# A change to a kernel

A Trainium2 kernel in Tile. Each change is traced through the code before it is run; then its result is given, and at the end why.

## The inputs

From the reference program:

~~~python
D_MODEL = 1024
BATCH = 1
SEQ = 2048
DEPTH = 2
GRID_W = 64
CTX_LEN = 256
N_MIXERS = 2
BLK = 128
WINDOW = 128
ROPE_BASE = 10000.0
EPS = 1e-6
NEG_INF = -1e30
A_HEADS = 16
A_KV_HEADS = 4
A_GROUP = A_HEADS // A_KV_HEADS
A_HEAD_DIM = 64
A_WIDTH = A_HEADS * A_HEAD_DIM
A_KV_WIDTH = A_KV_HEADS * A_HEAD_DIM
A_IN = A_WIDTH + 2 * A_KV_WIDTH + A_WIDTH
B_HEADS = 16
B_NOPE = 64
B_ROPE = 32
B_V = 64
B_Q_RANK = 256
B_KV_RANK = 128
B_WIDTH = B_HEADS * B_V
B_IN = B_Q_RANK + B_KV_RANK + B_ROPE + B_WIDTH
kernel_name = "hybrid_swa_sink_mla_dit_prefix"
_drawn_inputs = setup_inputs
def setup_inputs(seed: int = 0) -> dict:
    key = jax.random.key(seed)
    ks = jax.random.split(key, 24)
    f = jnp.float32
    D = D_MODEL
    def w(k, shape, fan_in):
        return jax.random.normal(k, shape, f) * fan_in ** -0.5
    def gain(k, n):
        return 1.0 + 0.02 * jax.random.normal(k, (n,), f)
    return {
        "x": jax.random.normal(ks[0], (BATCH, SEQ, D), f),
        "c": jax.random.normal(ks[1], (BATCH, D), f),
        "ctx": jax.random.normal(ks[2], (BATCH, CTX_LEN, D), f),
        "c_ctx": jax.random.normal(ks[3], (D,), f),
        "norm_g_0": gain(ks[4], D),
        "ada_w_0": w(ks[5], (D, 3 * D), D),
        "ada_b_0": 0.02 * jax.random.normal(ks[6], (3 * D,), f),
        "a_w_in_0": w(ks[7], (D, A_IN), D),
        "a_sinks_0": 0.5 * jax.random.normal(ks[8], (A_HEADS,), f),
        "a_w_o_0": w(ks[9], (A_WIDTH, D), A_WIDTH),
        "norm_g_1": gain(ks[10], D),
        "ada_w_1": w(ks[11], (D, 3 * D), D),
        "ada_b_1": 0.02 * jax.random.normal(ks[12], (3 * D,), f),
        "b_w_in_1": w(ks[13], (D, B_IN), D),
        "b_q_norm_1": gain(ks[14], B_Q_RANK),
        "b_w_uq_1": w(ks[15], (B_Q_RANK, B_HEADS * (B_NOPE + B_ROPE)), B_Q_RANK),
        "b_kv_norm_1": gain(ks[16], B_KV_RANK),
        "b_w_ukv_1": w(ks[17], (B_KV_RANK, B_HEADS * (B_NOPE + B_V)), B_KV_RANK),
        "b_w_o_1": w(ks[18], (B_WIDTH, D), B_WIDTH),
        "final_g": gain(ks[19], D),
    }
def setup_inputs(seed=0):
    import zlib
    import numpy as np
    out = dict(_drawn_inputs(seed))
    spreads = {}
    factors = {'norm_g_0': 8.0,
     'ada_b_0': 3.583,
     'a_sinks_0': 8.0,
     'norm_g_1': 8.0,
     'ada_b_1': 4.819,
     'b_q_norm_1': 8.0,
     'b_kv_norm_1': 8.0,
     'final_g': 2.824}
    for name, (base, spread) in spreads.items():
        noise = np.random.default_rng([zlib.crc32(name.encode()), seed]).standard_normal(out[name].shape)
        drawn = base * np.exp(spread * noise) if base else spread * noise
        out[name] = __import__('jax').numpy.asarray(drawn.astype(out[name].dtype))
    for name, factor in factors.items():
        out[name] = (out[name] * factor).astype(out[name].dtype)
    return out
~~~

## The kernel

This version passes the check below. Parts that the changes do not touch are left out, as marked.

~~~python
from contextlib import ExitStack
import concourse.bass as bass
import concourse.tile as tile
from concourse import mybir
from concourse.masks import make_identity
from concourse._compat import with_exitstack
F32 = mybir.dt.float32
F32R = mybir.dt.float32r
F16 = mybir.dt.float16
AF = mybir.ActivationFunctionType
ALU = mybir.AluOpType
AX = mybir.AxisListType
PSUM = bass.MemoryType.PSUM
DRAM = bass.MemoryType.DRAM
D = 1024
KT = 8
S = 2048
C = 256
T = S + C
NT = T // 128
NC_ = C // 128
EPS = 1e-6
PS = 15.0 * 0.6931471805599453
ET = mybir.EngineType
ORDERED = {ET.PE, ET.Activation, ET.DVE, ET.Pool}
# ... lines 26 to 32 stand in the diff
    def dma(out, in_):
        f = [a.bitcast(F32) if a.dtype == F32R else a for a in (out, in_)]
        nc.sync.dma_start(out=f[0], in_=f[1])
    def mk(name, bufs=1, side="left", space=None):
        return tc.alloc_tile_pool(name=name, bufs=bufs, side=side, reuse_waits="tile",
                                  **({} if space is None else dict(space=space)))
    def close(*pools):
        for p in pools:
            p.release()
    const = ctx.enter_context(tc.tile_pool(name="const", bufs=1))
    dram = ctx.enter_context(tc.tile_pool(name="dram", bufs=1, space=DRAM))
    def dtile(name, shape, dt=F32):
        return dram.tile(shape, dt, name=name, tag=name)
    ident = const.tile([128, 128], F32, name="ident", tag="ident")
    make_identity(nc, ident)
    mhalf = const.tile([128, 1], F32, name="mhalf", tag="mhalf")
# ... lines 49 to 55 stand in the diff
    x1_d = [dtile(f"x1d{t}", [128, D]) for t in range(NT)]
    qb_d = [[dtile(f"qbd{g}_{i}", [96, 4, 256]) for i in range(4)] for g in range(8)]
    krh_d = dtile("krhd", [32, T], F32R)
    krl_d = dtile("krld", [32, T], F32R)
    gb_d = [dtile(f"gbd{g}", [128, 8, 256]) for g in range(8)]
    ob_d = [dtile(f"obd{i}", [128, 8, 512]) for i in range(4)]
    def tok_src(t):
        return ctxt[0, t * 128:(t + 1) * 128, :] if t < NC_ else x[0, (t - NC_) * 128:(t - NC_ + 1) * 128, :]
    def rstd(pool, ss, n, name):
        ms = pool.tile([128, 1], F32, name=name + "m", tag=name + "m")
        V.tensor_scalar(out=ms, in0=ss, scalar1=1.0 / n, scalar2=EPS, op0=ALU.mult, op1=ALU.add)
        r0 = pool.tile([128, 1], F32, name=name + "r", tag=name + "r")
        G.tensor_tensor(out=r0, in0=ms, in1=mhalf, op=ALU.pow)
        t = pool.tile([128, 1], F32, name=name + "t", tag=name + "t")
        V.tensor_tensor(out=t, in0=r0, in1=r0, op=ALU.mult)
        V.tensor_tensor(out=t, in0=t, in1=ms, op=ALU.mult)
        V.tensor_scalar(out=t, in0=t, scalar1=-0.5, scalar2=1.5, op0=ALU.mult, op1=ALU.add)
        V.tensor_tensor(out=t, in0=t, in1=r0, op=ALU.mult)
        return t
    def split_w(raw, h, l):
# ... lines 76 to 109 stand in the diff
            t = pool.tile([128, D], F32, name=f"ab{i}", tag=f"ab{i}", bufs=1)
            dma(out=t, in_=ada_d[layer][s, i].partition_broadcast(128))
            res.append(t)
        return res
    def norm_mod_T(pool, small, ps, xt, Abc, Bbc, hH, hL, js, early=False):
        ss = small.tile([128, 1], F32, name="ss", tag="ss")
        hm = pool.tile([128, D], F32, name="hm", tag="hm")
        sq = hH[:, :, js] if early else hm.rearrange("p (k c) -> p k c", c=128)
        A.activation(out=sq, in_=xt.rearrange("p (k c) -> p k c", c=128), func=AF.Square, accum_out=ss)
        r = rstd(small, ss, D, "rs")
        V.scalar_tensor_tensor(out=hm, in0=xt, scalar=r, in1=Abc, op0=ALU.mult, op1=ALU.mult)
        V.tensor_tensor(out=hm, in0=hm, in1=Bbc, op=ALU.add)
        for u in range(2):
            p = ps.tile([128, 4, 128], F32, name="pt", tag="pt")
            for j in range(4):
                k = 4 * u + j
                PE.transpose(out=p[:, j, :], in_=hm[:, k * 128:(k + 1) * 128], identity=ident)
            us = slice(4 * u, 4 * u + 4)
            A.copy(out=hH[:, us, js], in_=p)
            V.tensor_tensor(out=hL[:, us, js], in0=p, in1=hH[:, us, js].bitcast(F32), op=ALU.subtract)
    work_1 = mk("a1k", 2)
# ... lines 131 to 175 stand in the diff
        V.tensor_reduce(out=m[:, 0:1], in_=vmx[:, 0], axis=AX.X, op=ALU.max)
# ... lines 177 to 307 stand in the diff
        for nh in range(2):
            ns = slice(nh * 512, (nh + 1) * 512)
            p = ps.tile([128, 512], F32, name="py", tag="py")
            for k in range(KT):
                PE.matmul(p, ogH[:, k, :], wH[:, k, ns], start=(k == 0), stop=False)
                PE.matmul(p, ogH[:, k, :], wL[:, k, ns], start=False, stop=False)
                PE.matmul(p, ogL[:, k, :], wH[:, k, ns], start=False, stop=(k == KT - 1))
# ... lines 315 to 323 left out
        dma(out=kc[:, kv], in_=kk_d[kv, :, :, 0:C])
    sink = w0p_2.tile([128, 16], F32, name="sink", tag="sink")
    dma(out=sink, in_=a_sinks.partition_broadcast(128))
    sink8 = w0p_2.tile([128, 16], F32, name="sink8", tag="sink8")
    V.tensor_scalar(out=sink8, in0=sink, scalar1=8.0, scalar2=None, op0=ALU.mult)
    msk = w0p_2.tile([128, 384], F32, name="msk", tag="msk")
    dma(out=msk, in_=mask)
    vals = {}
    def load_v(t):
        raw = kvp_2.tile([128, 4, 64], F32, name="vraw", tag="vraw")
        dma(out=raw.rearrange("p h d -> p (h d)"), in_=vv_d[t])
        if t < NC_:
            dst = w0p_2.tile([128, 4, 128], F16, name=f"vc{t}", tag=f"vc{t}")
        else:
            dst = kvp_2.tile([128, 4, 128], F16, name="vt", tag="vt", bufs=6)
        A.activation(out=dst[:, :, 0:64], in_=raw, func=AF.Copy, scale=vsc)
        V.scalar_tensor_tensor(out=dst[:, :, 64:128], in0=raw, scalar=vsc, in1=dst[:, :, 0:64],
                               op0=ALU.mult, op1=ALU.subtract)
# ... lines 342 to 345 left out
    units = [unit(t, kv) for t in range(NT) for kv in range(4)]
    ogs, rest = {}, []
    def load_unit(u):
        kv, t, wt = u["kv"], u["t"], u["wt"]
        hs = slice(kv * 4, kv * 4 + 4)
        if u["nw"]:
# ... lines 352 to 358 stand in the diff
        u["s"] = [None] * 4
        for j in wt if kv == 0 else []:
            if j not in vals:
                load_v(j)
    def score(u, g):
        nw, nk, kv, wt = u["nw"], u["nk"], u["kv"], u["wt"]
        q2, mx = u["q2"], u["mx"]
        s = u["s"][g] = work_2.tile([128, 640], F32, name="s4", tag="s4", bufs=11)
        if nw:
# ... lines 368 to 372 left out
            V.tensor_tensor_reduce(out=s[:, 0:nw], in0=p[:, 0:nw], in1=msk[:, m0:m0 + nw],
                                   op0=ALU.add, op1=ALU.max, scale=1.0, scalar=-3e38,
                                   accum_out=mx[:, g, 0:1])
# ... lines 376 to 378 left out
        V.tensor_scalar(out=s[:, nw:nk], in0=p[:, 0:256], scalar1=1.0, scalar2=None,
                        op0=ALU.mult, op1=ALU.max, accum_out=mx[:, g, 1:2])
    def maxima(u):
        hs = slice(u["kv"] * 4, u["kv"] * 4 + 4)
        mx = u["mx"]
        u["nm"] = nm = small_2.tile([128, 4], F32, name="nm", tag="nm")
# ... lines 385 to 389 left out
        V.tensor_scalar(out=nm, in0=nm, scalar1=-0.125, scalar2=PS, op0=ALU.mult, op1=ALU.add)
        u["sm"] = small_2.tile([128, 4], F32, name="sm", tag="sm")
        u["es"] = es_ = small_2.tile([128, 4], F32, name="es", tag="es")
        V.tensor_tensor(out=es_, in0=sink[:, hs], in1=nm, op=ALU.add)
    def expo(u, g):
        nk, s = u["nk"], u["s"][g]
        A.activation(out=s[:, 0:nk], in_=s[:, 0:nk], func=AF.Exp, bias=u["nm"][:, g:g + 1],
                     scale=0.125, accum_out=u["sm"][:, g:g + 1])
    def sums(u):
        sm, es_ = u["sm"], u["es"]
        A.activation(out=es_, in_=es_, func=AF.Exp)
        V.tensor_tensor(out=sm, in0=sm, in1=es_, op=ALU.add)
        V.reciprocal(out=sm, in_=sm)
    def halves(u):
        nh = u["nk"] - 128
# ... lines 405 to 415 left out
        pt = pst_2.tile([128, 4, 128], F32, name="pT", tag="pT")
        c0 = u["nk"] - 128
# ... lines 418 to 421 left out
        A.copy(out=ph, in_=pt)
        V.tensor_tensor(out=pl, in0=pt, in1=ph, op=ALU.subtract)
# ... lines 424 to 428 left out
            u["acc"] = psv_2.tile([128, 512], F32, name="pV", tag="pV")
        acc = u["acc"]
        vs = vals[(wt + [0, 1])[i]][:, kv, :]
        ph, pl = [u["ht"][:, :, w, i, :] for w in range(2)] if i < n - 1 else u["p"]
        PE.matmul(acc, vs, ph, start=(i == 0), stop=False)
        PE.matmul(acc, vs, pl, start=False, stop=(i == n - 1))
# ... lines 435 to 438 left out
        G.tensor_copy(out=rb, in_=u["sm"].unsqueeze(2).broadcast_to([128, 4, 64]))
# ... lines 440 to 442 left out
        A.activation(out=ri, in_=pr_[:, 0:2], func=AF.Copy, scale=vinv)
        gt = u["gt"]
        G.tensor_tensor(out=gt, in0=gt, in1=ri, op=ALU.mult)
        tl = mid_2.tile([64, 2, 2, 128], F32, name="tl", tag="tl")
        A.copy(out=tl, in_=acc[64:128, :].rearrange("p (j w q) -> p j w q", w=2, q=128))
# ... lines 448 to 451 left out
        G.tensor_tensor(out=o, in0=o, in1=gt, op=ALU.mult)
# ... lines 453 to 455 left out
        A.copy(out=ogH, in_=o)
        G.tensor_tensor(out=ogL, in0=o, in1=ogH.bitcast(F32), op=ALU.subtract)
# ... lines 458 to 484 left out
        rest.extend(lambda nh=nh, k=k: part(nh, k) for nh in range(2) for k in range(KT))
    def wo_part(k):
        raw = late_2.tile([128, D], F32, name="woraw", tag="xt")
        dma(out=raw, in_=a_w_o[k * 128:(k + 1) * 128, :])
        A.copy(out=woH[:, k], in_=raw)
        G.tensor_tensor(out=woL[:, k], in0=raw, in1=woH[:, k].bitcast(F32), op=ALU.subtract)
    nu = len(units)
    TI = 3
    NE = 2
    def stage(n, i):
        us = units[n] if n < nu else None
# ... lines 496 to 512 left out
        if us and i == 4:
            maxima(us)
        if rest and 0 < i < 5 and (n >= 7 or i < 3):
            rest.pop(0)()
        if uv and i == 5:
            uv.clear()
# ... lines 519 to 525 stand in the diff
    w1_2 = mk("a2w", 1, "right")
    late_2 = mk("a2l", 2, "right")
    pst_2 = mk("a2pt", 2, space=PSUM)
    psv_2 = mk("a2pv", 2, space=PSUM)
    psy_2 = mk("a2py", 1, "right", PSUM)
    woH = w1_2.tile([128, KT, D], F32R, name="woH", tag="woH")
    woL = w1_2.tile([128, KT, D], F32R, name="woL", tag="woL")
# ... lines 533 to 535 left out
            raw_3 = pre_2.tile([128, 4096], F32, name="wraw", tag="pre")
# ... lines 537 to 553 left out
    wH = w2_3.tile([128, KT, 416], F32R, name="wbH", tag="wbH")
    wL = w2_3.tile([128, KT, 416], F32R, name="wbL", tag="wbL")
    def split_in(raw, h, l, eng):
        A.copy(out=h, in_=raw)
        eng.tensor_tensor(out=l, in0=raw, in1=h.bitcast(F32), op=ALU.subtract)
    def gate_w(k):
        raw = raw_3[:, (k % 4) * 1024:(k % 4 + 1) * 1024]
        dma(out=raw, in_=b_w_in[k * 128:(k + 1) * 128, 416:1440])
        split_in(raw, wgH[:, k], wgL[:, k], V if k % 2 else G)
    def rope_b(dst, src, nh, lt, name):
        t1 = wk_3.tile([128, nh, 32], F32, name=name + "1", tag=name + "1")
        t2 = wk_3.tile([128, nh, 32], F32, name=name + "2", tag=name + "2")
        cb = csb[:, lt, :].unsqueeze(1).broadcast_to([128, nh, 32])
        V.tensor_tensor(out=t1, in0=src, in1=cb, op=ALU.mult)
        s5 = src.rearrange("p h (r w e) -> p h r w e", w=2, e=8)
        d5 = t2.rearrange("p h (r w e) -> p h r w e", w=2, e=8)
        n4 = snb[:, lt, :].rearrange("p (r w e) -> p r w e", w=2, e=8)
# ... lines 571 to 573 left out
        G.tensor_tensor(out=dst, in0=t1, in1=t2, op=ALU.add)
# ... lines 575 to 577 left out
        xt = work_3.tile([128, D], F32, name="xt", tag="xt", bufs=2)
        dma(out=xt, in_=x1_d[t])
# ... lines 580 to 582 left out
        def norm(j):
            t = 2 * gi + j
            if j == 0:
                if gi < NT // 2 - 1:
                    grp[gi] = [hp_3.tile([128, KT, 256], F32R, name=n, tag=n) for n in ("hbH", "hbL")]
                else:
                    last = pre_2.tile([128, 2, KT, 256], F32R, name="hb8", tag="pre")
                    grp[gi] = [last[:, 0], last[:, 1]]
            if t in (0, NC_):
                abs_[0] = load_ab(work_3, 1, 1 if t < NC_ else 0)
            norm_mod_T(work_3, small_3, pst_3, grp.pop(("x", t)), *abs_[0], *grp[gi], slice(j * 128, (j + 1) * 128), early=gi < 2)
            if t + 2 < NT:
                fetch(t + 2)
# ... lines 596 to 627 left out
            pc = pst_3.tile([128, 4, 128], F32, name="pt", tag="pt")
# ... lines 629 to 651 left out
            p = psm_3.tile([128, 512], F32, name="pm", tag="pm")
# ... lines 653 to 664 left out
            pq = pst_3.tile([128, 4, 128], F32, name="pt", tag="pt")
# ... lines 666 to 687 left out
    def gates_of(gi):
        hH, hL = grp[gi]
        st = {}
        def part(cb, u):
            cs_ = slice(cb * 128, (cb + 1) * 128)
            if u == 0:
                st["p"] = psg_3.tile([128, 512], F32, name="pg", tag="pg")
            p = st["p"]
            for k in range(4 * u, 4 * u + 4):
                PE.matmul(p[:, 0:256], wgH[:, k, cs_], hH[:, k, :], start=(k == 0), stop=False)
                PE.matmul(p[:, 0:256], wgH[:, k, cs_], hL[:, k, :], start=False, stop=False)
                PE.matmul(p[:, 0:256], wgL[:, k, cs_], hH[:, k, :], start=False, stop=(k == KT - 1))
            if u == 1:
                gs = wk_3.tile([128, 256], F32, name="gs", tag="gs", bufs=2)
                A.activation(out=gs, in_=p[:, 0:256], func=AF.Silu)
                dma(out=gb_d[gi - 1][:, cb, :], in_=gs)
# ... lines 704 to 706 left out
    def bounds():
        g2 = small_3.tile([128, 1], F32, name="g2", tag="g2", bufs=1)
        dma(out=g2, in_=b_kv_norm.rearrange("(p o) -> p o", o=1))
        V.tensor_tensor(out=g2, in0=g2, in1=g2, op=ALU.mult)
        wv = work_3.tile([128, 16, 64], F32, name="wv", tag="xt", bufs=2)
        dma(out=wv, in_=b_w_ukv.rearrange("p (h w d) -> p h w d", w=2, d=64)[:, :, 1, :])
        wv = wv.rearrange("p h d -> p (h d)")
        A.activation(out=wv, in_=wv, func=AF.Square)
        p = psm_3.tile([128, 512], F32, name="pm", tag="pm")
        for j in range(8):
            PE.matmul(p[:, j:j + 1], wv[:, j * 128:(j + 1) * 128], g2, start=True, stop=True)
        sc = small_3.tile([128, 8], F32, name="sc", tag="sc", bufs=1)
        V.tensor_scalar(out=sc, in0=p[:, 0:8], scalar1=1e-30, scalar2=None, op0=ALU.max)
        G.tensor_tensor(out=sc, in0=sc, in1=mhalf.broadcast_to([128, 8]), op=ALU.pow)
        V.tensor_scalar(out=sc, in0=sc, scalar1=2.0 ** 14 / 128.0 ** 0.5, scalar2=None, op0=ALU.mult)
        dma(out=svb_d.rearrange("(j p) -> p j", p=128), in_=sc)
        r = small_3.tile([128, 8], F32, name="sr", tag="sr", bufs=1)
        V.reciprocal(out=r, in_=sc)
# ... lines 725 to 736 stand in the diff
        split_in(wb_raw[:, k], wH[:, k], wL[:, k], V)
    csb = wp_3.tile([128, 16, 32], F32, name="csb", tag="csb")
    snb = wp_3.tile([128, 16, 32], F32, name="snb", tag="snb")
    dma(out=csb, in_=cos_b.rearrange("(t p) d -> p t d", p=128))
    dma(out=snb, in_=sin_b.rearrange("(t p) d -> p t d", p=128))
    gqk = wp_3.tile([128, 384], F32, name="gqk", tag="gqk")
    dma(out=gqk[:, 0:256], in_=b_q_norm.partition_broadcast(128))
    dma(out=gqk[:, 256:384], in_=b_kv_norm.partition_broadcast(128))
    u_raw = raw_3[:, 0:3072].rearrange("p (k n) -> p k n", n=1536)
    for i in range(2):
        dma(out=u_raw[:, i], in_=b_w_uq[i * 128:(i + 1) * 128, :])
# ... lines 748 to 759 left out
    together(front(1), [lambda k=k: gate_w(k) for k in range(KT)])
# ... lines 761 to 777 left out
        dma(out=kT[i][0][64:96, :], in_=krh_d)
        dma(out=kT[i][1][64:96, :], in_=krl_d)
    wu = {}
    def load_wu(j):
        raw = wu_4.tile([128, 4, 2, 64], F32, name="wuraw", tag="wuraw", bufs=1)
        dma(out=raw.rearrange("p h w d -> p (h w d)"), in_=b_w_ukv[:, j * 512:(j + 1) * 512])
        sb = wu_4.tile([128, 4, 64], F32, name="sb", tag="sb", bufs=1)
        dma(out=sb.rearrange("p h d -> p (h d)"), in_=svb_d[j * 256:(j + 1) * 256].partition_broadcast(128))
        G.tensor_tensor(out=raw[:, :, 1, :], in0=raw[:, :, 1, :], in1=sb, op=ALU.mult)
        H = wu_4.tile([128, 2, 4, 64], F32R, name="wuH", tag="wuH")
        L = wu_4.tile([128, 2, 4, 64], F32R, name="wuL", tag="wuL")
# ... lines 789 to 793 left out
        ks = slice(k0, k0 + kn)
        wH, wL = [t[:, (h % 4) * 64:(h % 4) * 64 + 64] for t in wu[h // 4][0]]
# ... lines 796 to 800 left out
        A.copy(out=kH[0:64, ks], in_=p[0:64, 0:kn])
        V.tensor_tensor(out=kL[0:64, ks], in0=p[0:64, 0:kn], in1=kH[0:64, ks].bitcast(F32), op=ALU.subtract)
# ... lines 803 to 805 left out
        wH, wL = wu[j][1]
# ... lines 807 to 812 left out
        A.copy(out=vt[:, :, 0:64], in_=pv)
        V.tensor_tensor(out=vt[:, :, 64:128], in0=pv, in1=vt[:, :, 0:64], op=ALU.subtract)
# ... lines 815 to 817 left out
        qf = q_4.tile([96, 2, 256], F32, name="qf", tag="qf", bufs=1)
# ... lines 819 to 922 left out
        def load():
            st["og"] = in_.tile([128, 8, 128], F32, name="og", tag="og")
            dma(out=st["og"], in_=ob_d[lt // 4][:, :, (lt % 4) * 128:(lt % 4 + 1) * 128])
            st["x"] = in_.tile([128, D], F32, name="xt", tag="xt")
            dma(out=st["x"], in_=x1_d[NC_ + lt])
            for w in "HL":
                st[w] = in_.tile([128, 8, 128], F32R, name="og" + w, tag="og" + w, bufs=1 + extra)
            A.copy(out=st["H"], in_=st["og"])
            G.tensor_tensor(out=st["L"], in0=st["og"], in1=st["H"].bitcast(F32), op=ALU.subtract)
        def part(nh, k):
            ns = slice(nh * 512, (nh + 1) * 512)
            if k == 0:
                st["p"] = psy_5.tile([128, 512], F32, name="py", tag="py")
            p = st["p"]
            PE.matmul(p, st["H"][:, k, :], woH_5[:, k, ns], start=(k == 0), stop=False)
            PE.matmul(p, st["H"][:, k, :], woL_5[:, k, ns], start=False, stop=False)
            PE.matmul(p, st["L"][:, k, :], woH_5[:, k, ns], start=False, stop=(k == KT - 1))
            if k < KT - 1:
                return
            x = st["x"]
            y = in_.tile([128, 512], F32, name="y", tag="y", bufs=1 + extra)
            V.tensor_tensor(out=y, in0=p, in1=gate1[:, ns], op=ALU.mult)
            V.tensor_tensor(out=x[:, ns], in0=x[:, ns], in1=y, op=ALU.add)
            if nh == 0:
                return
            ss = in_.tile([128, 1], F32, name="ss", tag="ss")
            A.activation(out=st["og"].rearrange("p k c -> p (k c)"), in_=x, func=AF.Square, accum_out=ss)
            st["r"] = rstd(in_, ss, D, "rf")
# ... lines 951 to 1014 left out
    for lt in range(2, S // 128):
        steps, end = out_steps(lt, last_5, 1)
        for f in steps + [end]:
            f()
    close(psy_5, psr_4, last_5, in_5, w1_5)
_INS = ['x', 'c', 'ctx', 'c_ctx', 'norm_g_0', 'ada_w_0', 'ada_b_0', 'a_w_in_0', 'a_sinks_0', 'a_w_o_0',
        'norm_g_1', 'ada_w_1', 'ada_b_1', 'b_w_in_1', 'b_q_norm_1', 'b_w_uq_1', 'b_kv_norm_1',
        'b_w_ukv_1', 'b_w_o_1', 'final_g']
# ... lines 1023 to 1038 stand in the diff
    return res
def kernel(**inputs):
    import numpy as _np
    import concourse.bacc as _bacc
# ... lines 1043 to 1051 left out
    for name, a in arrays.items():
        args.append(nc.dram_tensor(name, a.shape, _mybir.dt.from_np(a.dtype), kind="ExternalInput").ap())
    args.append(nc.dram_tensor("out_0_dram", (1, S, D), F32, kind="ExternalOutput").ap())
# ... lines 1055 to 1058 left out
~~~

## The check

Each version is built for the chip and then run in the instruction-level simulator with its race detector on. The run must end, and the outputs must be finite and agree with the reference within bounds. A version can fail by a data race, a semaphore race, a deadlock, NaN or inf, wrong values, a read of memory that it has not written, or a refusal by the build. The simulator fills memory that was never written with NaN and refuses most reads of bytes that still belong to an earlier tile. Tile gives a tile its slot at its first write; tiles of one tag take their slots in the order in which the code first writes them, while other ready work may be reordered; a deadlock over slots is found when the kernel is built. The race detector takes semaphore waits and drains, with what follows from them, as order. Queue order serves between TensorE's matmuls and transposes, except in the row-tile case below; on another engine it does not order a compute instruction's write after an earlier compute instruction's read, whatever the distance. It also counts as data races, when nothing orders them, two engines on one PSUM bank and 32-partition quadrant, reads included; two matmuls from different row tiles of one tiling mode into one bank and quadrant; and two Pool instructions in which different Q7 cores both read or both write the same 16 partitions, the cores being counted from each operand's start partition. A wait on an engine's compute instruction covers its earlier compute instructions. Most reads of SBUF or PSUM bytes last written under another tensor's name are refused, padding included.

## Change 1, to the kernel above

~~~diff
--- before.py
+++ after.py
@@ -26,7 +26,7 @@
 @with_exitstack
 def body(ctx: ExitStack, tc: tile.TileContext, x, c, ctxt, c_ctx, norm_g_0, ada_w_0, ada_b_0,
          a_w_in, a_sinks, a_w_o, norm_g_1, ada_w_1, ada_b_1, b_w_in, b_q_norm, b_w_uq,
-         b_kv_norm, b_w_ukv, b_w_o, final_g, cos_a, sin_a, cos_b, sin_b, mask, out,
+         b_kv_norm, b_w_ukv, b_w_o, final_g, rot_a, cos_b, sin_b, mask, out,
          dump=None, last_phase=9):
     nc = tc.nc
     V, A, G, PE = nc.vector, nc.scalar, nc.gpsimd, nc.tensor
@@ -49,7 +49,7 @@
     V.memset(mhalf, -0.5)
     vsc = const.tile([128, 1], F32, name="vsc", tag="vsc")
     vinv = const.tile([128, 1], F32, name="vinv", tag="vinv")
-    q2_d = [dtile(f"q2d{t}", [128, 16, 128], F32R) for t in range(NT)]
+    q2_d = [dtile(f"q2d{g}", [16, 128, 384], F32R) for g in range(NT // 3)]
     kk_d = dtile("kkd", [4, 128, 2, T], F32R)
     vv_d = [dtile(f"vvd{t}", [128, 256]) for t in range(NT)]
     ga_d = [dtile(f"gad{t}", [128, 8, 384]) for t in range(NT // 3)]
@@ -76,34 +76,14 @@
         G.tensor_scalar(out=h, in0=raw, scalar1=1.0, scalar2=0.0, op0=ALU.mult, op1=ALU.add)
         G.tensor_tensor(out=l, in0=raw, in1=h.bitcast(F32), op=ALU.subtract)
     silT = const.tile([128, 16], F32, name="silT", tag="silT")
-    def cond(pool, ps):
-        cs = pool.tile([16, 128], F32, name="cs", tag="cs")
-        dma(out=cs[0:8], in_=c.rearrange("o (k p) -> (o k) p", p=128))
-        dma(out=cs[8:16], in_=c_ctx.rearrange("(k p) -> k p", p=128))
-        sl = pool.tile([16, 128], F32, name="sl", tag="sl")
-        A.activation(out=sl, in_=cs, func=AF.Silu)
-        p = ps.tile([128, 512], F32, name="pa", tag="pa")
-        PE.transpose(out=p[:, 0:16], in_=sl, identity=ident[0:16, 0:16])
-        V.tensor_copy(out=silT, in_=p[:, 0:16])
-    def ada(pool, ps, ada_w, ada_b, norm_g, rows_d):
-        for n in (2, 3, 0, 1, 4, 5):
-            w = pool.tile([128, KT, 512], F32, name="adaw", tag="adaw")
-            ns = slice(n * 512, (n + 1) * 512)
-            hs = slice((n % 2) * 512, (n % 2 + 1) * 512)
-            dma(out=w, in_=ada_w[:, ns].rearrange("(k p) n -> p k n", p=128))
-            brow = pool.tile([2, 512], F32, name="brow", tag="brow")
-            dma(out=brow, in_=ada_b[ns].partition_broadcast(2))
-            p = ps.tile([128, 512], F32, name="pa", tag="pa")
-            for k in range(KT):
-                PE.matmul(p[0:2, :], silT[:, k::8], w[:, k, :], start=(k == 0), stop=(k == KT - 1))
-            row = pool.tile([2, 512], F32, name="row", tag="row")
-            V.tensor_tensor(out=row, in0=p[0:2, :], in1=brow, op=ALU.add)
-            if n // 2 == 1:
-                grow = pool.tile([2, 512], F32, name="grow", tag="grow")
-                dma(out=grow, in_=norm_g[hs].partition_broadcast(2))
-                V.scalar_tensor_tensor(out=row, in0=row, scalar=1.0, in1=grow, op0=ALU.add, op1=ALU.mult)
-            dma(out=rows_d[:, n // 2, hs], in_=row)
     ada_d = [dtile(f"adad{i}", [2, 3, D]) for i in range(2)]
+    cols_0 = const.tile([128, 2, KT, 2], F32, name="cols0", tag="cols0")
+    def together(*lists):
+        n = max(len(l) for l in lists)
+        for i in range(n):
+            for l in lists:
+                for q in range(i * len(l) // n, (i + 1) * len(l) // n):
+                    l[q]()
     def load_ab(pool, layer, s):
         res = []
         for i in (1, 0):
@@ -131,45 +111,68 @@
     small_1 = mk("a1s", 4)
     wp_1 = mk("a1w", 12, "right")
     x_1 = mk("a1x", 2, "right")
-    pool = mk("ada0", 2, "right")
-    ps = mk("ada0p", 4, "right", PSUM)
-    cond(pool, ps)
-    ada(pool, ps, ada_w_0, ada_b_0, norm_g_0, ada_d[0])
-    close(ps, pool)
     hp_1 = mk("a1h", 3, "right")
     pst_1 = mk("a1pt", 4, space=PSUM)
     psm_1 = mk("a1pm", 4, "right", PSUM)
-    csa = work_1.tile([128, 16, 64], F32, name="csa", tag="csa", bufs=1)
-    sna = work_1.tile([128, 16, 64], F32, name="sna", tag="sna", bufs=1)
-    dma(out=csa, in_=cos_a.rearrange("(t p) d -> p t d", p=128))
-    dma(out=sna, in_=sin_a.rearrange("(t p) d -> p t d", p=128))
-    def rope(dst, src, nh, lt, cs, sn, e, tmp):
-        cb = cs[:, lt, :].unsqueeze(1).broadcast_to([128, nh, 4 * e])
-        t1, t2 = tmp
-        V.tensor_tensor(out=t1, in0=src, in1=cb, op=ALU.mult)
-        s5 = src.rearrange("p h (r w e) -> p h r w e", w=2, e=e)
-        d5 = t2.rearrange("p h (r w e) -> p h r w e", w=2, e=e)
-        n4 = sn[:, lt, :].rearrange("p (r w e) -> p r w e", w=2, e=e)
-        for w in range(2):
-            nb = n4[:, :, w, :].unsqueeze(1).broadcast_to([128, nh, 2, e])
-            V.tensor_tensor(out=d5[:, :, :, w, :], in0=s5[:, :, :, 1 - w, :], in1=nb, op=ALU.mult)
-        G.tensor_tensor(out=dst, in0=t1, in1=t2, op=ALU.add)
-    def rope_sb(ps_ap, nh, t, name):
-        qr = work_1.tile([128, 8, 64], F32, name=name, tag=name)[:, 0:nh]
-        src = ps_ap.rearrange("p (h d) -> p h d", d=64)
-        if t < NC_:
-            A.copy(out=qr, in_=src)
-        else:
-            t1 = work_1.tile([128, 8, 64], F32, name="rt1", tag=name + "1")[:, 0:nh]
-            t2 = work_1.tile([128, 8, 64], F32, name="rt2", tag=name + "2")[:, 0:nh]
-            rope(qr, src, nh, t - NC_, csa, sna, 16, (t1, t2))
-        return qr
-    def pair_T(qr, n):
-        p = pst_1.tile([128, 4, 128], F32, name="pt", tag="pt")
-        qf = qr.rearrange("p h d -> p (h d)")
-        for j in range(n):
-            PE.transpose(out=p[:, j, :], in_=qf[:, j * 128:(j + 1) * 128], identity=ident)
-        return p
+    def bank():
+        return pst_1.tile([128, 4, 128], F32, name="pt", tag="pt")
+    def cond(pool):
+        cs = pool.tile([16, 128], F32, name="cs", tag="cs", bufs=1)
+        dma(out=cs[0:8], in_=c.rearrange("o (k p) -> (o k) p", p=128))
+        dma(out=cs[8:16], in_=c_ctx.rearrange("(k p) -> k p", p=128))
+        A.activation(out=cs, in_=cs, func=AF.Silu)
+        p = bank()
+        PE.transpose(out=p[:, 0, 0:16], in_=cs, identity=ident[0:16, 0:16])
+        V.tensor_copy(out=silT, in_=p[:, 0, 0:16])
+    def ada0(pool, n):
+        ns = slice(n * 512, (n + 1) * 512)
+        hs = slice((n % 2) * 512, (n % 2 + 1) * 512)
+        brow = pool.tile([2, 2, 512], F32, name="brow", tag="brow", bufs=1)
+        dma(out=brow[:, 0], in_=ada_b_0[ns].partition_broadcast(2))
+        if n // 2 == 1:
+            dma(out=brow[:, 1], in_=norm_g_0[hs].partition_broadcast(2))
+        p = bank().rearrange("p a b -> p (a b)")
+        for k in range(KT):
+            w = pool.tile([128, 512], F32, name="adaw", tag="adaw", bufs=5)
+            dma(out=w, in_=ada_w_0[k * 128:(k + 1) * 128, ns])
+            PE.matmul(p[0:2, :], silT[:, k::8], w, start=(k == 0), stop=(k == KT - 1))
+        row = brow[:, 0]
+        V.tensor_tensor(out=row, in0=p[0:2, :], in1=row, op=ALU.add)
+        if n // 2 == 1:
+            V.scalar_tensor_tensor(out=row, in0=row, scalar=1.0, in1=brow[:, 1], op0=ALU.add, op1=ALU.mult)
+        p = bank()
+        for j in range(4):
+            PE.transpose(out=p[:, j, 0:2], in_=row[:, j * 128:(j + 1) * 128], identity=ident[0:2, 0:2])
+        V.tensor_copy(out=cols_0[:, n // 2, (n % 2) * 4:(n % 2) * 4 + 4, :], in_=p[:, :, 0:2])
+    ones = x_1.tile([128, 1], F32, name="ones", tag="ones", bufs=1)
+    V.memset(ones, 1.0)
+    def ada1(layer, n):
+        ada_w, ada_b, norm_g = ((ada_w_0, ada_b_0, norm_g_0), (ada_w_1, ada_b_1, norm_g_1))[layer]
+        ns = slice(n * 512, (n + 1) * 512)
+        hs = slice((n % 2) * 512, (n % 2 + 1) * 512)
+        conds = range(2 if n < 4 or layer == 0 else 1)
+        acc = [x_1.tile([128, 512], F32, name=f"adacc{s}", tag=f"adacc{s}", bufs=1) for s in conds]
+        for k in range(KT):
+            w = x_1.tile([128, 512], F32, name="adw", tag="adw")
+            dma(out=w, in_=ada_w[k * 128:(k + 1) * 128, ns])
+            for s in conds:
+                sc = silT[:, s * 8 + k:s * 8 + k + 1]
+                if k == 0:
+                    V.tensor_scalar(out=acc[s], in0=w, scalar1=sc, scalar2=None, op0=ALU.mult)
+                else:
+                    V.scalar_tensor_tensor(out=acc[s], in0=w, scalar=sc, in1=acc[s], op0=ALU.mult, op1=ALU.add)
+        rows = x_1.tile([1, 2, 512], F32, name="adrow", tag="adrow", bufs=1)
+        dma(out=rows[:, 0, :], in_=ada_b[ns].unsqueeze(0))
+        if n // 2 == 1:
+            dma(out=rows[:, 1, :], in_=norm_g[hs].unsqueeze(0))
+        for s in conds:
+            p = bank().rearrange("p a b -> p (a b)")
+            PE.matmul(p[0:1, :], ones, acc[s], start=True, stop=True)
+            row = acc[s][0:1, :]
+            V.tensor_tensor(out=row, in0=p[0:1, :], in1=rows[:, 0, :], op=ALU.add)
+            if n // 2 == 1:
+                V.scalar_tensor_tensor(out=row, in0=row, scalar=1.0, in1=rows[:, 1, :], op0=ALU.add, op1=ALU.mult)
+            dma(out=ada_d[layer][s:s + 1, n // 2, hs], in_=row)
     vmx = work_1.tile([128, 2, NT], F32, name="vmx", tag="vmx", bufs=1)
     def value_scale():
         m = small_1.tile([128, 2], F32, name="vm", tag="vm", bufs=1)
@@ -177,131 +180,164 @@
         V.tensor_reduce(out=m[:, 1:2], in_=vmx[:, 1], axis=AX.X, op=ALU.min)
         V.tensor_scalar(out=m[:, 1:2], in0=m[:, 1:2], scalar1=-1.0, scalar2=None, op0=ALU.mult)
         V.tensor_tensor(out=m[:, 0:1], in0=m[:, 0:1], in1=m[:, 1:2], op=ALU.max)
-        p = pst_1.tile([128, 4, 128], F32, name="pt", tag="pt")
+        p = bank()
         PE.transpose(out=p[0:1, 0, :], in_=m[:, 0:1], identity=ident)
         r = small_1.tile([1, 128], F32, name="vr", tag="vr", bufs=1)
         V.reduce_max(out=r[:, 0:1], in_=p[0:1, 0, :], axis=AX.X)
         V.tensor_scalar(out=r[:, 0:1], in0=r[:, 0:1], scalar1=1e-30, scalar2=2.0 ** -14, op0=ALU.max, op1=ALU.mult)
         V.tensor_copy(out=r[:, 1:128], in_=r[:, 0:1].broadcast_to([1, 127]))
-        p = pst_1.tile([128, 4, 128], F32, name="pt", tag="pt")
+        p = bank()
         PE.transpose(out=p[:, 0, 0:1], in_=r, identity=ident[0:1, 0:1])
         V.tensor_copy(out=vinv, in_=p[:, 0, 0:1])
         V.reciprocal(out=vsc, in_=vinv)
-    def fin_kv(p, t):
-        kr = rope_sb(p[:, 0:256], 4, t, "qr")
+    hts, tabs = {}, {}
+    def modulated(g):
+        xs = []
+        def load(j):
+            xt = work_1.tile([128, D], F32, name="xt", tag="xt", bufs=3)
+            dma(out=xt, in_=tok_src(3 * g + j))
+            xs.append(xt)
+            if j == 2:
+                tabs[g] = work_1.tile([128, 2, 384], F32, name="csa", tag="csa", bufs=3)
+                dma(out=tabs[g], in_=rot_a[:, :, g * 384:(g + 1) * 384])
+        def norm(j):
+            ss = small_1.tile([128, 1], F32, name="ss", tag="ss")
+            xr = work_1.tile([128, D], F32, name="xr", tag="xr", bufs=3)
+            A.activation(out=xr, in_=xs[j], func=AF.Square, accum_out=ss)
+            r = rstd(small_1, ss, D, "rs")
+            G.tensor_scalar(out=xr, in0=xs[j], scalar1=r, scalar2=None, op0=ALU.mult)
+            xs[j] = xr
+        def turned(k):
+            if k == 0:
+                hts[g] = [hp_1.tile([128, KT, 384], F32R, name=nm, tag=nm) for nm in ("hH", "hL")]
+            hH, hL = hts[g]
+            p = bank()
+            for j in range(3):
+                PE.transpose(out=p[:, j, :], in_=xs[j][:, k * 128:(k + 1) * 128], identity=ident)
+            p = p.rearrange("p a b -> p (a b)")
+            tmp = work_1.tile([128, 384], F32, name="tmp", tag="tmp")
+            for s, lo, hi in ((1, 0, 256), (0, 256, 384)) if g == 0 else ((0, 0, 384),):
+                ca, cb = [cols_0[:, i, k, s:s + 1] for i in (1, 0)]
+                A.activation(out=hH[:, k, lo:hi], in_=p[:, lo:hi], func=AF.Identity, bias=cb, scale=ca)
+                V.tensor_scalar(out=tmp[:, lo:hi], in0=p[:, lo:hi], scalar1=ca, scalar2=cb, op0=ALU.mult, op1=ALU.add)
+            V.tensor_tensor(out=hL[:, k, :], in0=tmp, in1=hH[:, k, :].bitcast(F32), op=ALU.subtract)
+        return ([lambda j=j: load(j) for j in range(3)] + [lambda j=j: norm(j) for j in range(3)]
+                + [lambda k=k: turned(k) for k in range(KT)])
+    COLS = (1024, 0, 512, 1536, 2048)
+    ws = {}
+    def weights(wi, ks):
+        res = ws.setdefault(wi, {})
+        for k in ks:
+            raw = x_1.tile([128, 512], F32, name="wraw", tag="wraw", bufs=4)
+            dma(out=raw, in_=a_w_in[k * 128:(k + 1) * 128, COLS[wi]:COLS[wi] + 512])
+            H = wp_1.tile([128, 512], F32R, name="wH", tag="wH")
+            L = wp_1.tile([128, 512], F32R, name="wL", tag="wL")
+            if wi > 2:
+                split_w(raw, H, L)
+            else:
+                for u in range(2):
+                    us = slice(256 * u, 256 * u + 256)
+                    if wi == 0 and u == 1:
+                        split_w(raw[:, us], H[:, us], L[:, us])
+                    else:
+                        split_w(raw[:, us].rearrange("p (m w e) -> p w m e", w=2, e=16),
+                                *[a[:, us].rearrange("p (w m e) -> p w m e", w=2, e=16) for a in (H, L)])
+            res[k] = (H, L)
+    def block(wi, g, c0):
+        hH, hL = hts[g]
+        wH, wL = [[ws[wi][k][i] for k in range(KT)] for i in range(2)]
+        cs_ = slice(c0, c0 + 128)
+        p = psm_1.tile([128, 512], F32, name="pm", tag="pm")
+        for k in range(KT):
+            PE.matmul(p[:, 0:384], wH[k][:, cs_], hH[:, k, :], start=(k == 0), stop=False)
+            PE.matmul(p[:, 0:384], wH[k][:, cs_], hL[:, k, :], start=False, stop=False)
+            PE.matmul(p[:, 0:384], wL[k][:, cs_], hH[:, k, :], start=False, stop=(k == KT - 1))
+        return p[:, 0:384]
+    def heads(wi, g, u):
+        ps_ = []
+        def fin():
+            cs_, sn = [tabs[g][:, i, :] for i in range(2)]
+            t = [work_1.tile([128, 2, 384], F32, name=f"rt{i}", tag=f"rt{i}") for i in range(2)]
+            for w in range(2):
+                V.tensor_tensor(out=t[0][:, w], in0=ps_[w], in1=cs_, op=ALU.mult)
+                V.tensor_tensor(out=t[1][:, w], in0=ps_[1 - w], in1=sn, op=ALU.mult)
+            for w, op in enumerate((ALU.subtract, ALU.add)):
+                G.tensor_tensor(out=t[0][:, w], in0=t[0][:, w], in1=t[1][:, w], op=op)
+            H = work_1.tile([128, 2, 384], F32R, name="qH", tag="qH")
+            L = work_1.tile([128, 2, 384], F32R, name="qL", tag="qL")
+            A.copy(out=H, in_=t[0])
+            V.tensor_tensor(out=L, in0=t[0], in1=H.bitcast(F32), op=ALU.subtract)
+            for i, a in enumerate((H, L)):
+                for w in range(2):
+                    r0 = 32 * w
+                    if wi == 0:
+                        for o in range(2):
+                            dma(out=kk_d[:, r0 + 64 * o:r0 + 64 * o + 32, i, g * 384:(g + 1) * 384], in_=a[:, w])
+                    else:
+                        h0 = 8 * (wi - 1) + 4 * u
+                        dma(out=q2_d[g][h0:h0 + 4, r0 + 64 * i:r0 + 64 * i + 32, :], in_=a[:, w])
+        def part(w):
+            ps_.append(block(wi, g, 256 * u + 128 * w))
+            if w == 1:
+                fin()
+        return [lambda w=w: part(w) for w in range(2)]
+    def values(g, j):
+        t = 3 * g + j
+        hH, hL = hts[g]
+        wH, wL = [[ws[0][k][i] for k in range(KT)] for i in range(2)]
+        js = slice(j * 128, (j + 1) * 128)
+        p = psm_1.tile([128, 512], F32, name="pm", tag="pm")[:, 0:256]
+        for k in range(KT):
+            PE.matmul(p, hH[:, k, js], wH[k][:, 256:512], start=(k == 0), stop=False)
+            PE.matmul(p, hH[:, k, js], wL[k][:, 256:512], start=False, stop=False)
+            PE.matmul(p, hL[:, k, js], wH[k][:, 256:512], start=False, stop=(k == KT - 1))
         vv = work_1.tile([128, 256], F32, name="vv", tag="vv")
-        A.copy(out=vv, in_=p[:, 256:512])
+        A.copy(out=vv, in_=p)
         for i, op in enumerate((ALU.max, ALU.min)):
-            V.tensor_reduce(out=vmx[:, i, t:t + 1], in_=p[:, 256:512], axis=AX.X, op=op)
+            V.tensor_reduce(out=vmx[:, i, t:t + 1], in_=p, axis=AX.X, op=op)
         dma(out=vv_d[t], in_=vv)
-        kk = work_1.tile([128, 2, 4, 128], F32R, name="kk", tag="kk", bufs=1)
-        pk = pair_T(kr, 2)
-        for w in range(2):
-            rows = slice(64 * w, 64 * w + 64)
-            for o in range(2):
-                dst = slice(64 * o, 64 * o + 64)
-                A.copy(out=kk[dst, 0, w::2, :], in_=pk[rows, 0:2, :])
-                V.tensor_tensor(out=kk[dst, 1, w::2, :], in0=pk[rows, 0:2, :],
-                                in1=kk[dst, 0, w::2, :].bitcast(F32), op=ALU.subtract)
-        for w in range(2):
-            dma(out=kk_d[:, :, w, t * 128:(t + 1) * 128].rearrange("v p t -> p v t"), in_=kk[:, w])
-    def fin_q(p, t, half):
-        qr = rope_sb(p, 8, t, "qr")
-        q2 = work_1.tile([128, 8, 128], F32R, name="q2", tag="q2")
-        pk = pair_T(qr, 4)
-        for w in range(2):
-            rows = slice(64 * w, 64 * w + 64)
-            A.copy(out=q2[0:64, w::2, :], in_=pk[rows])
-            V.tensor_tensor(out=q2[64:128, w::2, :], in0=pk[rows], in1=q2[0:64, w::2, :].bitcast(F32),
-                            op=ALU.subtract)
-        dma(out=q2_d[t][:, half * 8:half * 8 + 8, :], in_=q2)
-    ones = x_1.tile([128, 1], F32, name="ones", tag="ones", bufs=1)
-    V.memset(ones, 1.0)
-    def ada1(n):
-        ns = slice(n * 512, (n + 1) * 512)
-        hs = slice((n % 2) * 512, (n % 2 + 1) * 512)
-        acc = [x_1.tile([128, 512], F32, name=f"adacc{s}", tag=f"adacc{s}", bufs=1) for s in range(2)]
-        for k in range(KT):
-            w = x_1.tile([128, 512], F32, name="adw", tag="adw")
-            dma(out=w, in_=ada_w_1[k * 128:(k + 1) * 128, ns])
-            for s in range(2 if n < 4 else 1):
-                sc = silT[:, s * 8 + k:s * 8 + k + 1]
-                if k == 0:
-                    V.tensor_scalar(out=acc[s], in0=w, scalar1=sc, scalar2=None, op0=ALU.mult)
-                else:
-                    V.scalar_tensor_tensor(out=acc[s], in0=w, scalar=sc, in1=acc[s], op0=ALU.mult, op1=ALU.add)
-        rows = x_1.tile([1, 2, 512], F32, name="adrow", tag="adrow", bufs=1)
-        dma(out=rows[:, 0, :], in_=ada_b_1[ns].unsqueeze(0))
-        if n // 2 == 1:
-            dma(out=rows[:, 1, :], in_=norm_g_1[hs].unsqueeze(0))
-        for s in range(2 if n < 4 else 1):
-            p = pst_1.tile([128, 4, 128], F32, name="pt", tag="pt").rearrange("p a b -> p (a b)")
-            PE.matmul(p[0:1, :], ones, acc[s], start=True, stop=True)
-            row = acc[s][0:1, :]
-            V.tensor_tensor(out=row, in0=p[0:1, :], in1=rows[:, 0, :], op=ALU.add)
-            if n // 2 == 1:
-                V.scalar_tensor_tensor(out=row, in0=row, scalar=1.0, in1=rows[:, 1, :], op0=ALU.add, op1=ALU.mult)
-            dma(out=ada_d[1][s:s + 1, n // 2, hs], in_=row)
-    def modulated(hf):
-        hts = []
-        for g in range(3 * hf, 3 * hf + 3):
-            hH = hp_1.tile([128, KT, 384], F32R, name="hH", tag="hH")
-            hL = hp_1.tile([128, KT, 384], F32R, name="hL", tag="hL")
-            for j in range(3):
-                t = 3 * g + j
-                xt = work_1.tile([128, D], F32, name="xt", tag="xt")
-                dma(out=xt, in_=tok_src(t))
-                if t in (0, NC_):
-                    ab_1[0] = load_ab(work_1, 0, 1 if t < NC_ else 0)
-                norm_mod_T(work_1, small_1, pst_1, xt, *ab_1[0], hH, hL, slice(j * 128, (j + 1) * 128))
-            hts.append((g, hH, hL))
-        return hts
-    ab_1 = {}
-    COLS = (1024, 0, 512, 1536, 2048)
-    def project_in(hts, wi, filler):
-        col = COLS[wi]
-        wH, wL = [], []
-        for k in range(KT):
-            raw = x_1.tile([128, 512], F32, name="wraw", tag="wraw", bufs=4)
-            dma(out=raw, in_=a_w_in[k * 128:(k + 1) * 128, col:col + 512])
-            wH.append(wp_1.tile([128, 512], F32R, name="wH", tag="wH"))
-            wL.append(wp_1.tile([128, 512], F32R, name="wL", tag="wL"))
-            split_w(raw, wH[k], wL[k])
-        for g, hH, hL in hts:
-            if wi < 3:
-                for j in range(3):
-                    js = slice(j * 128, (j + 1) * 128)
-                    p = psm_1.tile([128, 512], F32, name="pm", tag="pm")
-                    for k in range(KT):
-                        PE.matmul(p, hH[:, k, js], wH[k], start=(k == 0), stop=False)
-                        PE.matmul(p, hH[:, k, js], wL[k], start=False, stop=False)
-                        PE.matmul(p, hL[:, k, js], wH[k], start=False, stop=(k == KT - 1))
-                    if wi == 0:
-                        fin_kv(p, 3 * g + j)
-                    else:
-                        fin_q(p, 3 * g + j, wi - 1)
-            else:
-                for cb in range(4):
-                    cs_ = slice(cb * 128, (cb + 1) * 128)
-                    p = psm_1.tile([128, 512], F32, name="pm", tag="pm")
-                    for k in range(KT):
-                        PE.matmul(p[:, 0:384], wH[k][:, cs_], hH[:, k, :], start=(k == 0), stop=False)
-                        PE.matmul(p[:, 0:384], wH[k][:, cs_], hL[:, k, :], start=False, stop=False)
-                        PE.matmul(p[:, 0:384], wL[k][:, cs_], hH[:, k, :], start=False, stop=(k == KT - 1))
-                    gs = x_1.tile([128, 384], F32, name="gs", tag="gs")
-                    A.activation(out=gs, in_=p[:, 0:384], func=AF.Silu)
-                    dma(out=ga_d[g][:, (wi - 3) * 4 + cb, :], in_=gs)
-                    for _ in range(min(len(filler), 2)):
-                        filler.pop(0)()
-    ADA1 = ({1: (0,), 2: (1,), 3: (2,)}, {1: (3,), 2: (4,), 3: (5,)})
+    def gate_part(wi, g, cb):
+        p = block(wi, g, cb * 128)
+        gs = x_1.tile([128, 384], F32, name="gs", tag="gs")
+        A.activation(out=gs, in_=p, func=AF.Silu)
+        dma(out=ga_d[g][:, (wi - 3) * 4 + cb, :], in_=gs)
+    def project_in(wi, g):
+        if wi == 0:
+            return heads(0, g, 0) + [lambda j=j: values(g, j) for j in range(3)]
+        if wi < 3:
+            return heads(wi, g, 0) + heads(wi, g, 1)
+        return [lambda cb=cb: gate_part(wi, g, cb) for cb in range(4)]
+    def run(*lists):
+        together(*[l for l in lists if l])
+    pool = mk("ada0", 2, "right")
+    cond(pool)
+    for n in (2, 3, 0, 1):
+        ada0(pool, n)
+    first = modulated(0)
+    for f in first[0:3]:
+        f()
+    weights(0, range(KT))
+    for f in first[3:]:
+        f()
+    close(pool)
+    ADA = ({1: (0, 4), 2: (0, 5), 3: (1, 2)}, {0: (1, 3), 1: (1, 0), 2: (1, 1), 3: (1, 4), 4: (1, 5)})
     for hf in range(2):
-        hts = modulated(hf)
+        g0 = 3 * hf
         for wi in range(5 - hf):
-            project_in(hts, wi, [])
+            for g in range(g0, g0 + 3):
+                side = []
+                if wi == 0 and g < g0 + 2:
+                    side = modulated(g + 1)
+                if wi == 4 and g == g0 + 2:
+                    side = modulated(g0 + 3)
+                if g == g0 + 2:
+                    weights((wi + 1) % 5, range(4))
+                run(project_in(wi, g), side)
+            weights((wi + 1) % 5, range(4, KT))
             if hf == 1 and wi == 0:
                 value_scale()
-            for n in ADA1[hf].get(wi, ()):
-                ada1(n)
+            if wi in ADA[hf]:
+                ada1(*ADA[hf][wi])
     def out_proj(ps, og, ogH, ogL, wH, wL, fin):
         A.copy(out=ogH, in_=og)
         G.tensor_tensor(out=ogL, in0=og, in1=ogH.bitcast(F32), op=ALU.subtract)
@@ -352,7 +388,7 @@
             u["kw"] = kvp_2.tile([128, 2, 384], F32R, name="kw", tag="kw", bufs=2)
             dma(out=u["kw"][:, :, 0:u["nw"]], in_=kk_d[kv, :, :, wt[0] * 128:(wt[-1] + 1) * 128])
         u["q2"] = work_2.tile([128, 4, 128], F32R, name="q2", tag="q2", bufs=3)
-        dma(out=u["q2"], in_=q2_d[t][:, hs, :])
+        dma(out=u["q2"], in_=q2_d[t // 3][hs, :, (t % 3) * 128:(t % 3 + 1) * 128].rearrange("h p t -> p h t"))
         u["gt"] = work_2.tile([128, 2, 128], F32, name="gt", tag="gt", bufs=5)
         dma(out=u["gt"], in_=ga_d[t // 3][:, 2 * kv:2 * kv + 2, (t % 3) * 128:(t % 3 + 1) * 128])
         u["mx"] = small_2.tile([128, 4, 2], F32, name="mx", tag="mx")
@@ -519,7 +555,7 @@
     load_unit(units[0])
     load_v(0)
     load_v(1)
-    project_in(hts, 4, [lambda n=n, i=i: stage(n, i) for n in range(NE) for i in range(6)])
+    run([f for g in range(3, 6) for f in project_in(4, g)], [lambda n=n, i=i: stage(n, i) for n in range(NE) for i in range(6)])
     close(psm_1, hp_1, x_1, wp_1)
     mid_2 = mk("a2m", 2)
     pre_2 = mk("a2p", 1, "right")
@@ -725,12 +761,6 @@
         for w in range(2):
             for o in range(2):
                 V.tensor_copy(out=inv[64 * o:64 * o + 64, w::2], in_=r[64 * w:64 * w + 64, :])
-    def together(*lists):
-        n = max(len(l) for l in lists)
-        for i in range(n):
-            for l in lists:
-                for q in range(i * len(l) // n, (i + 1) * len(l) // n):
-                    l[q]()
     fetch(0)
     fetch(1)
     for k in range(KT):
@@ -1023,16 +1053,23 @@
 def _constants():
     import numpy as np
     res = {}
+    t = np.arange(S)
+    rows = {}
     for nm, rot in (("a", 64), ("b", 32)):
         nf = rot // 4
-        t = np.arange(S)
         inv = np.float32(10000.0) ** (-np.arange(nf, dtype=np.float32) / np.float32(nf))
         ar = (t // 64).astype(np.float32)[:, None] * inv
         ac = (t % 64).astype(np.float32)[:, None] * inv
-        ang = np.concatenate([ar, ar, ac, ac], axis=-1).astype(np.float32)
-        sgn = np.tile(np.repeat(np.array([-1.0, 1.0], np.float32), nf), 2)
-        res[f"cos_{nm}"] = np.cos(ang).astype(np.float32)
-        res[f"sin_{nm}"] = (np.sin(ang) * sgn).astype(np.float32)
+        rows[nm] = np.concatenate([ar, ac], axis=-1).astype(np.float32)
+    rot = np.zeros((128, 2, T), np.float32)
+    rot[:, 0, :C] = 1.0
+    for i, f in enumerate((np.cos, np.sin)):
+        rot[:, i, C:] = np.tile(f(rows["a"]).astype(np.float32).T, (4, 1))
+    res["rot_a"] = rot
+    r = rows["b"].reshape(S, 2, 1, 8)
+    sgn = np.array([-1.0, 1.0], np.float32).reshape(1, 1, 2, 1)
+    res["cos_b"] = np.broadcast_to(np.cos(r), (S, 2, 2, 8)).astype(np.float32).reshape(S, 32)
+    res["sin_b"] = (np.sin(r) * sgn).astype(np.float32).reshape(S, 32)
     q = np.arange(128)[:, None]
     k = np.arange(384)[None, :] - 128
     res["mask"] = np.where(np.abs(q - k) <= 128, 0.0, -1e30).astype(np.float32)
~~~

### Trace

1. The diff in order.
- Signature: `cos_a, sin_a` become `rot_a`.
- `q2_d` becomes six `[16, 128, 384]` DRAM tiles.
- `cond` and `ada` go; `cols_0` (const) is new and `together` moves up.
- Pool `ada0` is now opened after `hp_1` and has no PSUM pool. `bank()`, `cond`, `ada0` and `ada1(layer, n)` use the four `pt` banks.
- `rope`, `fin_kv`, `fin_q`, the old `modulated` and `project_in` give way to closures with tags `xt`, `xr`, `csa`, `tmp`, `rt0/1`, `qH/qL`, `vv`.
- The driver loop has a table `ADA`.
- `load_unit` reads the new `q2_d`; `run` replaces the filler; `_constants` builds `rot_a`.

2. Weight permutation. For `wi` 1 and 2 and for K, each 256-column half is read as `p (m w e) -> p w m e`, with m=8, w=2, e=16. It is written as `(w m e)`. Does `block(wi, g, 256*u + 128*w)` then yield matching pairs? PSUM row = 32*head + 16*r + e for half w. `rot_a` tiles 32 angle rows (16 `ar`, 16 `ac`) four times, the same order. Context columns hold cos 1 and sin 0. `fin` forms x0·cos − x1·sin and x1·cos + x0·sin, which is the old signed rotation. Values (`wi == 0 and u == 1`) stay unpermuted. This agrees.

3. Head layout. K half w goes to rows 32w..32w+31, and again 64 rows up, for `i` = H and L. Rows 0..127 are all written: o=0,w=0: 0..31; w=1: 32..63; o=1: 64..127. Q puts H at rows 0..63 and L at 64..127, as the old `q2` did. `h0 = 8*(wi-1)+4*u` gives 0, 4, 8, 12. The within-head permutation is the same for Q and K, so dot products keep their value. The DMA destination `[4, 32, 384]` against source `[128, 384]` has equal counts in the same order; whether the builder accepts differing ranks is not shown.

4. Modulation of layer 0. `silT[:, k::8]` gives rows c and c_ctx. Chunks 2 and 3 get `(1+x)*norm_g`; 0 and 1 are shift. `cols_0[:, n//2, 4*(n%2)+j, s]` is filled for n = 2, 3, 0, 1, so both i and all eight k are written before `turned`. Group 0 splits at column 256, with s=1 below and s=0 above. ScalarE takes `[128,1]` scale and bias, and VectorE pointer scalars are legal. Pool reads only SBUF in `norm`. Nothing is open here.

5. Slots and banks. `pst_1` 4 + `psm_1` 4 = 8 banks. Do 12 weight slots suffice? At g = g0+2, eight are in use and `range(4)` takes the remaining four; `range(4, KT)` follows the last `block` of the old set, whose readers already stand earlier in code. `hp_1` has 3 slots: `modulated(3)` beside (wi 4, g 2) takes group 0's slot, last read at (wi 4, g 0). `modulated(4)` during hf=1, wi=0, g=3 takes group 1's. `csa` has 3 slots and group 0's last reader is wi=2. Each wait is met by earlier work.

6. Space at the peak, with `ada0` open. const, printed tags only, 800 (ident 512, mhalf/vsc/vinv 96, silT 64, cols 128). `work_1`: xt 12288, xr 12288, csa 9216, tmp 3072, rt 12288, q 12288, vv 2048, vmx 160 = 63648. `small_1` about 1056. Right: 49152 + 23584 + 73728 + 14848 = 161312. The sum of these is 226816 bytes. That is over the 212992 that the Trainium skill's SBUF page leaves after the descriptor scratch, and under the 229376 active. Is the scratch reserved here? All printed DMAs use `nc.sync`, and the build options are in omitted lines. In the passing code the second phase's visible tags beside `wp_1, x_1, hp_1` come to about: right 146464, s4/q2/gt 39424, kc/vc/msk/sinks 11904, kw/vraw/vt 14336, const 672 = 212800, before the small statistics and omitted tags. That suggests a limit above 212992 but does not settle it.

7. The `ADA` table. The old calls were `ADA1 = ({1: (0,), 2: (1,), 3: (2,)}, {1: (3,), 2: (4,), 3: (5,)})`, all n 0..5 for layer 1. The new loop is `for wi in range(5 - hf)` with `if wi in ADA[hf]: ada1(*ADA[hf][wi])`.
- hf=0, wi 0..4: wi=1 gives (0,4), wi=2 gives (0,5), wi=3 gives (1,2).
- hf=1, wi 0..3: (1,3), (1,0), (1,1), (1,4).
- Key 4 of `ADA[1]`, `(1, 5)`, needs wi=4 with hf=1, and `range(4)` ends at 3.

Is it called elsewhere? The projection for wi=4 in the second half is the later `run([f for g in range(3, 6) for f in project_in(4, g)], ...)`. That has no `ada1`. Unchanged omitted lines cannot hold a valid call, because `ada1` previously took one argument. So `ada1(1, 5)` never executes.

8. What is unwritten. For n=5, `n // 2` = 2 and `hs` = 512:1024, so `ada_d[1][0:1, 2, 512:1024]` has no writer. Nothing else writes `ada_d[1]`: `ada0` now goes to `cols_0`. Chunk 2 is the gate. Layer 1's output uses `V.tensor_tensor(out=y, in0=p, in1=gate1[:, ns], op=ALU.mult)` for nh=0 and 1, so columns 512..1023 are needed. The load of `gate1` is in omitted lines, but the old code computed n=5 for row 0 only (`2 if n < 4 else 1`), and this is its one evident consumer. The DRAM bytes are therefore read before any write and hold NaN.

9. Layer 0's gate: (0,4) and (0,5) write both conditions before the second phase. `load_ab(work_3, 1, ...)` needs chunks 0..3 of layer 1, written by (1,0) to (1,3). The hole is only the gate's second half.

10. `q2_d` read: `[hs, :, 128 columns].rearrange("h p t -> p h t")` gives `[128, 4, 128]`, matching the tile. `value_scale` runs after hf=1, wi=0, when all 18 columns of `vmx` exist. Cos and sin for b keep shape `[S, 32]` with element order (r, w, e), as before.

11. Weighing. The missing `ada1(1, 5)` is certain on every schedule: 512 gate values have no writer and are consumed at the end. The space total is a possible earlier refusal, made less likely by the passing code's own sum. The forecast is a read of never-written memory, with NaN as its visible symptom.

Verdict before the run: it reads memory that it has not written, or goes out of bounds (chance of passing: 3 in 100).

### Result

The version produced NaN or inf.

~~~text
NonfiniteError: adad1_166 has 65536 nan elements, 50%
~~~

## Trying a fix

Steps 7 and 8 found it: key 4 of `ADA[1]` is never reached, so `ada1(1, 5)` never runs. `adad1_166` is `ada_d[1]`; 65536 is 128 partitions times the unwritten 512 gate columns, half of a 128 by 1024 broadcast. The call must move to a reached slot.

~~~diff
--- before.py
+++ after.py
@@ -321,5 +321,5 @@
         f()
     close(pool)
-    ADA = ({1: (0, 4), 2: (0, 5), 3: (1, 2)}, {0: (1, 3), 1: (1, 0), 2: (1, 1), 3: (1, 4), 4: (1, 5)})
+    ADA = ({1: (0, 4), 2: (0, 5), 3: (1, 2), 4: (1, 5)}, {0: (1, 3), 1: (1, 0), 2: (1, 1), 3: (1, 4)})
     for hf in range(2):
         g0 = 3 * hf
~~~

With `hf` 0, `range(5 - hf)` reaches `wi` 4, so the call runs once and fills row 0, columns 512 to 1023, of the gate. All six layer 1 chunks then have a writer. No tag or byte is added; `adacc0`, `adrow` and the bank wait on earlier work only. The build already passed the space question. What remains is a race or wrong values that the NaN hid in the rewritten projections, which the trace found in agreement. Chance of passing: 88 in 100.

The patched version passed the check.

The pass confirms that the missing call was the fault. The patch cures it: `ada1(1, 5)` now runs at `wi` 4 of the first half, so the gate's second half has a writer. Nothing in the change is given up. Key 0 of `ADA[0]`, also free, was another place. The 128 by 1024 broadcast rests on the left-out load of `gate1`. The patched version was not run on a chip.

## Why change 1 failed

A table entry acts only if the loop reaches its key: `if wi in ADA[hf]` skips a key beyond `range(5 - hf)` without an error. The rule comes from the code's loop bounds, and the NaN fill from the stated check. Before the change, `ADA1` used only keys 1 to 3, which both halves reach.

A chip would be harmed, though this was not run: the missing gate values multiply the projection in `in1=gate1[:, ns]`, and whatever DRAM held would be used.

The trace in hindsight. The cause was right: the trace called it a read of never-written memory "with NaN as its visible symptom", and the run reported that NaN. Steps 7 and 8 decided it and hold: one ran the table against `range(4)`, the other named the missing columns. Step 8's use of `gate1` rested on a left-out load, which the message's count supports. Step 6 drew its limit from partly omitted tags; since the run reached this read, the space that it totalled was not refused. The same result settles step 3's doubt about the differing DMA ranks, which the builder accepted. The patched version then passed, so no second fault lay behind the NaN for this check to find.

To carry over. When calls move into a table keyed by a loop index, enumerate the keys each trip really reaches, especially where the last trip was split off into separate code, and match the calls made against every chunk that is read later.
